# A change to a kernel

A Trainium2 kernel in raw Bass. Each change is traced through the code before it is run; then its result is given, and at the end why.

## The inputs

From the reference program:

~~~python
D_MODEL = 1024
BATCH = 1
SEQ = 512
DEPTH = 2
CHUNK = 64
D_FF = 2816
FFN_RES = 0.5
D_CONV = D_MODEL // 2
CONV_A_WIDTH = 31
N_HEADS_B = 8
HEAD_DIM = 64
D_ATTN = N_HEADS_B * HEAD_DIM
Q_BLOCK = 128
CONV_C_WIDTH = 3
D_SHORT = D_MODEL
N_EVEN = (DEPTH + 1) // 2
N_ODD = DEPTH // 2
D_IN_EVEN = 2 * D_CONV + 3 * D_ATTN + N_HEADS_B
D_IN_ODD = 3 * D_SHORT
EPS = 1e-6
kernel_name = "hybrid_conformer_fox_shortconv_trunk"
_drawn_inputs = setup_inputs
def setup_inputs(seed: int = 0) -> dict:
    key = jax.random.key(seed)
    ks = iter(jax.random.split(key, 32))
    f32 = jnp.float32
    def nrm(shape, fan_in):
        return jax.random.normal(next(ks), shape, f32) * (fan_in ** -0.5)
    def gain(shape):
        return 1.0 + 0.02 * jax.random.normal(next(ks), shape, f32)
    return {
        "x": jax.random.normal(next(ks), (BATCH, SEQ, D_MODEL), f32),
        "ffn1_norm": gain((DEPTH, D_MODEL)),
        "ffn1_w_gate": nrm((DEPTH, D_MODEL, D_FF), D_MODEL),
        "ffn1_w_up": nrm((DEPTH, D_MODEL, D_FF), D_MODEL),
        "ffn1_w_down": nrm((DEPTH, D_FF, D_MODEL), D_FF),
        "mix_norm": gain((DEPTH, D_MODEL)),
        "ffn2_norm": gain((DEPTH, D_MODEL)),
        "ffn2_w_gate": nrm((DEPTH, D_MODEL, D_FF), D_MODEL),
        "ffn2_w_up": nrm((DEPTH, D_MODEL, D_FF), D_MODEL),
        "ffn2_w_down": nrm((DEPTH, D_FF, D_MODEL), D_FF),
        "ev_w_in": nrm((N_EVEN, D_MODEL, D_IN_EVEN), D_MODEL),
        "ev_b_f": jax.random.uniform(next(ks), (N_EVEN, N_HEADS_B), f32, 1.0, 5.0),
        "ev_conv_w": nrm((N_EVEN, CONV_A_WIDTH, D_CONV), CONV_A_WIDTH),
        "ev_conv_b": 0.01 * jax.random.normal(next(ks), (N_EVEN, D_CONV), f32),
        "ev_conv_norm": gain((N_EVEN, D_CONV)),
        "ev_q_norm": gain((N_EVEN, HEAD_DIM)),
        "ev_k_norm": gain((N_EVEN, HEAD_DIM)),
        "ev_w_out": nrm((N_EVEN, D_CONV + D_ATTN, D_MODEL), D_CONV + D_ATTN),
        "od_w_in": nrm((N_ODD, D_MODEL, D_IN_ODD), D_MODEL),
        "od_conv_w": nrm((N_ODD, CONV_C_WIDTH, D_SHORT), CONV_C_WIDTH),
        "od_w_out": nrm((N_ODD, D_SHORT, D_MODEL), D_SHORT),
    }
def setup_inputs(seed=0):
    import zlib
    import numpy as np
    out = dict(_drawn_inputs(seed))
    spreads = {}
    factors = {'ffn1_norm': 3.495,
     'ffn2_norm': 4.824,
     'ev_conv_b': 5.274,
     'ev_conv_norm': 4.657,
     'ev_q_norm': 8.0,
     'ev_k_norm': 8.0}
    for name, (base, spread) in spreads.items():
        noise = np.random.default_rng([zlib.crc32(name.encode()), seed]).standard_normal(out[name].shape)
        drawn = base * np.exp(spread * noise) if base else spread * noise
        out[name] = __import__('jax').numpy.asarray(drawn.astype(out[name].dtype))
    for name, factor in factors.items():
        out[name] = (out[name] * factor).astype(out[name].dtype)
    return out
~~~

## The kernel

This version passes the check below. Parts that the changes do not touch are left out, as marked.

~~~python
import math
from contextlib import ExitStack
import concourse.bass as bass
from concourse import mybir
P = 128
BANKS = 8
EPS = 1e-6
MASKED = -1.0e30
class Phase:
    def __init__(self, kind, units, row_tiles, **more):
        self.kind, self.units, self.row_tiles = kind, units, row_tiles
        self.groups = units // 4
        self.norm = more.get("norm")
# ... lines 14 to 21 left out
    for n, ph in enumerate(phases):
        ph.unit0, ph.pair0, ph.act0, ph.h0, ph.pair_end = unit, pair, gate_act, h, pair
# ... lines 24 to 33 left out
def trunk(nc, t_in, out):
# ... lines 35 to 37 left out
    _, S, D = x_in.shape
    FF = t_in["ffn1_w_gate"].shape[2]
    CONV = t_in["ev_conv_w"].shape[2]
    TAPS = t_in["ev_conv_w"].shape[1]
    TAPS_C = t_in["od_conv_w"].shape[1]
    HEADS = t_in["ev_b_f"].shape[1]
    HD = t_in["ev_q_norm"].shape[1]
    ATT = HEADS * HD
    KD, KF, TB = D // P, FF // P, S // P
    CB, AB = CONV // P, ATT // P
    HALF = KF // 2
# ... lines 49 to 58 left out
    phases = plan(
        swiglu("ffn1", 0, 0, 1)
        + [Phase("pair", 2 * CB, KD, norm=1, gate="sigmoid", weights=(even_in, CONV, even_in, 0)),
           Phase("qk", QK, KD, norm=1, weights=(even_in, 2 * CONV)),
           Phase("v", KD // 2, KD, norm=1, weights=(even_in, 2 * CONV + 2 * ATT)),
           Phase("out", 2 * KD, CB, next_norm=2, source="cat", weights=w["ev_w_out"])]
# ... lines 65 to 71 left out
    A_GATE, VP, A_OUT = phases[2], phases[4], phases[5]
    LAST = phases[-1]
    base = -(-nc.sbuf_base // 64) * 64
    end = [base]
    def room(nbytes):
        at = end[0]
        end[0] += -(-nbytes // 32) * 32
        return at
    def at(name, shape, dt, offset):
        return nc.alloc_sbuf_tensor_at(name, shape, dt, offset=offset)
    def own(name, shape, dt=f32):
        return at(name, shape, dt, room(4 * math.prod(shape[1:])))
    ROW = 4 * S
    SLOT = P * HALF
    x = own("x", [P, KD, S])
    XG = room(2 * KD * ROW)
    xg_hi, xg_lo = at("xg_hi", [P, KD, S], f32r, XG), at("xg_lo", [P, KD, S], f32r, XG + KD * ROW)
    H = room(2 * KF * ROW)
# ... lines 90 to 92 left out
    rstd = own("rstd", [P, S])
    GATE, ACTED, SCALED, HID = room(2 * ROW), room(2 * ROW), room(ROW), room(ROW)
    gate = at("gate", [P, 2, S], f32, GATE)
    acted = at("acted", [P, 2, S], f32, ACTED)
    scaled = at("scaled", [P, S], f32, SCALED)
# ... lines 98 to 104 stand in the diff
    GAINS = 6 * KD
    GAIN_COL = [(n % 3 * 2 + n // 3) * KD for n in range(6)]
    FIRST = 2 * KD
    V_CB, V_CN, V_OD = GAINS, GAINS + CB, GAINS + 2 * CB
    V_Q = V_OD + TAPS_C * KD
    NVEC = V_Q + 2
    vec = own("vec", [P, NVEC])
    conv_w = own("conv_w", [P, TAPS * CB])
# ... lines 113 to 125 stand in the diff
    q_hi, q_lo = at("q_hi", [P, AB, S], f32r, H), at("q_lo", [P, AB, S], f32r, H + AB * ROW)
    k_hi, k_lo = at("k_hi", [P, AB, S], f32r, H + 2 * AB * ROW), at("k_lo", [P, AB, S], f32r, H + 3 * AB * ROW)
    VAT = H + 4 * AB * ROW
    v_hi, v_lo = at("v_hi", [P, TB, ATT], f32r, VAT), at("v_lo", [P, TB, ATT], f32r, VAT + TB * ATT * 4)
    wf_hi, wf_lo = at("wf_hi", [P, KD, P], f32r, VAT), at("wf_lo", [P, KD, P], f32r, VAT + KD * P * 4)
# ... lines 131 to 136 left out
    assert AIN + CB * ROW <= H + 2 * KF * ROW
    a_mean, a_log, a_rough, a_corr = (at(name, [P, S], f32, AIN + n * ROW)
                                       for n, name in enumerate(("a_mean", "a_log", "a_rough", "a_corr")))
    a_act = [at(f"a_act{b}", [P, S], f32, off)
# ... lines 141 to 160 stand in the diff
              for c in range(2)] for par in range(2)]
    pt_lo = [[at(f"pt_lo{par}{c}", [P, HALF_ROWS[c], WIDE], f32r,
# ... lines 163 to 174 left out
    DVE_TILES, ACT_TILES = [0, 2], [1, 3]
# ... lines 176 to 182 left out
    CUM_AT = 6
# ... lines 184 to 204 left out
    def raws(ap):
        return ap.bitcast(f32)
    with ExitStack() as ctx:
        bank = [ctx.enter_context(nc.psum_tensor(f"bank{i}", [P, S], f32)) for i in range(BANKS)]
        def sem(name):
            return ctx.enter_context(nc.semaphore(name))
# ... lines 211 to 213 left out
        vec_arrived, conv_arrived, wf_arrived = sem("vec_arrived"), sem("conv_arrived"), sem("wf_arrived")
# ... lines 215 to 220 left out
        x_turned = sem("x_turned")
        x_new, xhi_ready, xlo_ready = sem("x_new"), sem("xhi_ready"), sem("xlo_ready")
        sq_ready, sq_added, sq_cleared = sem("sq_ready"), sem("sq_added"), sem("sq_cleared")
        log_ready = sem("log_ready")
        ssq_done, mean_ready, root_ready, rstd_ready = (
            sem("ssq_done"), sem("mean_ready"), sem("root_ready"), sem("rstd_ready"))
        gate_scaled, gate_acted, gate_ready, pair_out = (
            sem("gate_scaled"), sem("gate_acted"), sem("gate_ready"), sem("pair_out"))
        hhi_ready, hlo_ready = sem("hhi_ready"), sem("hlo_ready")
        step = sem("step")
        wf_cleared, wfhi_ready, wflo_ready, f_done = (
            sem("wf_cleared"), sem("wfhi_ready"), sem("wflo_ready"), sem("f_done"))
# ... lines 233 to 244 stand in the diff
        scores_done, max_ready, exp_done = sem("scores_done"), sem("max_ready"), sem("exp_done")
        probs_turned, pthi_ready, ptlo_ready, pv_done = (
            sem("probs_turned"), sem("pthi_ready"), sem("ptlo_ready"), sem("pv_done"))
        ohi_ready, olo_ready = sem("ohi_ready"), sem("olo_ready")
        conv_done, a_sq, a_added, a_sum = sem("conv_done"), sem("a_sq"), sem("a_added"), sem("a_sum")
        am_ready, ar_ready = sem("am_ready"), sem("ar_ready")
        a_scaled, a_acted, ahi_ready, alo_ready = (
            sem("a_scaled"), sem("a_acted"), sem("ahi_ready"), sem("alo_ready"))
        conv3_step, conv3_done, y_gated = sem("conv3_step"), sem("conv3_done"), sem("y_gated")
        y_out, yhi_ready, ylo_ready = sem("y_out"), sem("yhi_ready"), sem("ylo_ready")
# ... lines 255 to 260 stand in the diff
            if ph.kind == "v":
                return tensor[:, slot, 0:2 * ATT].rearrange("p (k n) -> p k n", k=2)
            return tensor[:, slot, 0:ph.row_tiles * P].rearrange("p (k n) -> p k n", k=ph.row_tiles)
        @block.sync
        def _(sp):
            def load(ph, g, u):
                if isinstance(ph.weights, tuple) and ph.kind == "pair":
                    gw, gc, uw, uc = ph.weights
                    src, c0 = (gw, gc) if u % 2 == 0 else (uw, uc)
                    rows = src.rearrange("(k p) n -> p k n", p=P)
                    src = rows[:, :, bass.ds(c0 + (g * 2 + u // 2) * P, P)]
                elif ph.kind == "resid" and ph.row_tiles == HALF:
                    rows = ph.weights.rearrange("(k p) n -> p k n", p=P)
                    k0 = (u % 2) * HALF
                    src = rows[:, k0:k0 + HALF, bass.ds((g * 2 + u // 2) * P, P)]
                elif ph.kind == "out":
                    tile, k0 = out_unit(g, u)
                    src = ph.weights.rearrange("(k p) n -> p k n", p=P)[:, k0:k0 + CB, tile * P:(tile + 1) * P]
# ... lines 279 to 291 left out
            def load_vectors():
# ... lines 293 to 298 left out
                sp.dma_start(vec_rows[V_OD - FIRST:V_Q - FIRST, :],
                              t_in["od_conv_w"][0].rearrange("t (k p) -> (t k) p", p=P)).then_inc(vec_arrived, 16)
                for n, name in enumerate(("ev_q_norm", "ev_k_norm")):
                    for half in range(2):
                        row = V_Q + n - FIRST
                        sp.dma_start(vec_rows[row:row + 1, half * HD:(half + 1) * HD], t_in[name])\
                            .then_inc(vec_arrived, 16)
                sp.dma_start(conv_rows[:, :], t_in["ev_conv_w"][0].rearrange("t (b p) -> (t b) p", p=P))\
                    .then_inc(conv_arrived, 16)
# ... lines 308 to 314 stand in the diff
                sp.dma_start(x_rows[:, :, cols], x_in[0].rearrange("(t p) d -> p t d", p=P)[:, :, cols])\
                    .then_inc(x_arrived[i], 16)
                if i == 0:
                    load(phases[0], 0, 0)
# ... lines 319 to 333 left out
        def _(pool):
# ... lines 335 to 340 stand in the diff
            pool.memset(head_sel[:, :, :], 0.0).then_inc(sel_ready, 1)
            pool.wait_ge(sel_ready, 1)
            for t in range(QK):
                for half in range(2):
# ... lines 345 to 347 left out
            pool.memset(raws(mask_r[:, :]), 0.0).then_inc(mask_cleared, 1)
            pool.wait_ge(mask_cleared, 1)
            pool.affine_select(out=mask_r[:, P:2 * P], in_=raws(mask_r[:, P:2 * P]), compare_op=ALU.is_ge,
                               fill=MASKED, base=0, pattern=[[-1, P]], channel_multiplier=1).then_inc(sel_ready, 1)
# ... lines 352 to 398 left out
            for ph in phases:
# ... lines 400 to 412 left out
                if ph is A_GATE:
# ... lines 414 to 417 left out
                    for n in range(2):
                        for half in range(2):
                            view = head_fan[n][:, half::2, :].rearrange("r j (a c) -> r j a c", a=2)
                            pool.affine_select(out=view, in_=view, compare_op=ALU.not_equal, fill=1.0,
                                               base=-2 * (half * AB + n * AB // 2),
                                               pattern=[[-2, AB // 2], [-1, 2], [0, HD]], channel_multiplier=1)\
                                .then_inc(fan_ready, 1)
# ... lines 425 to 442 stand in the diff
                    for par in range(2):
                        for pt in (pt_hi[par], pt_lo[par]):
                            for c in range(2):
                                pool.memset(raws(pt[c][:, HALF_ROWS[c] - 1, 0:P]), 0.0).then_inc(pt_cleared, 1)
                    pool.wait_ge(ssq_done, 2)
                    for t in range(STEPS):
# ... lines 449 to 455 left out
                        if t in A_SQ[1:]:
# ... lines 457 to 460 left out
                            first = sq[:, 0, :] if b == 1 else sq_sum[:, :]
# ... lines 462 to 470 left out
        def _(act):
            act.dma_start(first_rows[:, :], t_in["ffn1_norm"].rearrange("l (k p) -> (l k) p", p=P))\
                .then_inc(first_arrived, 16)
            def split_hi(ph, g, u):
# ... lines 475 to 484 left out
                else:
# ... lines 486 to 491 stand in the diff
                    act.wait_ge(sq_added, j + (KD * norm - 1))
                one = bass.ds(j, 1)
                act.activation(xg_hi[:, one, :], x[:, one, :], ACT.Copy, scale=vec[:, bass.ds(j + GAIN_COL[norm], 1)])\
                    .then_inc(xhi_ready, 1)
                act.activation(sq[:, half:half + 1, :], x[:, one, :], ACT.Square).then_inc(sq_ready, 1)
            logs = [0]
            def norm_root(ready, n, mean, out_log, out_rough, done):
                logs[0] += 1
                act.wait_ge(ready, n)
# ... lines 501 to 506 stand in the diff
                    for u in range(4):
                        f, par = g * 2 + u // 2, u // 2
                        if not (first and u in (1, 2)):
                            split_hi(ph, g, u + 2)
# ... lines 511 to 519 stand in the diff
                        if u % 2 == 0 and ph.gate != "none":
                            func = ACT.Silu if ph.gate == "silu" else ACT.Sigmoid
                            act.wait_ge(gate_scaled, f + (ph.pair0 + 1))
                            if not first:
                                act.wait_ge(gate_ready, f + (ph.pair0 - 1))
# ... lines 525 to 527 left out
                        if u % 2 == 1 and ph.gate == "silu":
                            act.wait_ge(pair_out, f + (ph.pair0 + 1))
# ... lines 530 to 611 left out
            def attention(ph):
                for t in range(STEPS):
# ... lines 614 to 651 left out
                    if t == A_ROOT:
                        norm_root(am_ready, 1, a_mean[:, :], a_log[:, :], a_rough[:, :], ar_ready)
# ... lines 654 to 665 stand in the diff
                    pair(ph)
                elif ph.kind == "resid":
# ... lines 668 to 675 left out
                elif ph.kind == "qk":
# ... lines 677 to 680 left out
                    for i in range(ph.units):
# ... lines 682 to 685 left out
                        act.activation(qk_sq_at[i % 4], qk_raw[:, i, :], ACT.Square).then_inc(qk_sq, 1)
                        if i == 1:
                            act.wait_ge(lf_abs, 1)
                            act.activation(lf[2][:, :], lf[1][:, :], ACT.Exp, scale=-1.0).then_inc(lf_exp, 1)
                            act.wait_ge(lf_exp, 1)
# ... lines 691 to 710 stand in the diff
                    qk_high(3)
                    conv_taps(ACT_TAPS_V[2])
                    split_hi(ph, 0, 3)
                    for n in range(AB, QK):
# ... lines 715 to 727 left out
        def _(dve):
            links = [0]
            def link(instruction):
                links[0] += 1
                instruction.then_inc(step, 1)
                dve.wait_ge(step, links[0])
# ... lines 734 to 749 left out
            def xg_low(j, norm):
                dve.wait_ge(xhi_ready, j + (KD * norm + 1))
                one = bass.ds(j, 1)
                dve.scalar_tensor_tensor(xg_lo[:, one, :], x[:, one, :], vec[:, bass.ds(j + GAIN_COL[norm], 1)],
                                         raws(xg_hi[:, one, :]), ALU.mult, ALU.subtract).then_inc(xlo_ready, 1)
            def invert(mean, rough_, corr_, out_):
                link(dve.tensor_tensor(corr_, rough_, rough_, ALU.mult))
                link(dve.scalar_tensor_tensor(corr_, corr_, -0.5, mean, ALU.mult, ALU.mult))
                return dve.scalar_tensor_tensor(out_, corr_, 1.5, rough_, ALU.add, ALU.mult)
# ... lines 759 to 785 left out
            def pair(ph):
                def group(g):
                    first = isinstance(g, int) and g == 0
                    for u in range(4):
# ... lines 790 to 797 stand in the diff
                            split_lo(ph, g, 4)
                        if first and u == 3 and ph is phases[0]:
                            dve.wait_ge(vec_turned, 2)
                            dve.tensor_copy(vec[:, FIRST:NVEC], bank[7][:, 0:NVEC - FIRST]).then_inc(vec_ready, 1)
                            dve.tensor_copy(conv_w[:, :], bank[7][:, P:P + TAPS * CB]).then_inc(vec_ready, 1)
                        if first and u == 0:
                            dve.wait_ge(ssq_done, ph.norm + 1)
# ... lines 805 to 889 left out
            def qk_low(n):
# ... lines 891 to 893 left out
                dve.scalar_tensor_tensor(lo[:, t % AB, :], qk_nrm[:, n % 2, :], qk_gain[:, t // AB:t // AB + 1],
                                         raws(hi[:, t % AB, :]), ALU.mult, ALU.subtract).then_inc(qklo_ready, 1)
            heads = slice(0, 2 * HEADS)
            def head_mean(n):
                dve.wait_ge(qk_sum, AB * n)
# ... lines 899 to 906 stand in the diff
                    dve.tensor_scalar(a_mean[:, :], bank[3][:, :], 1.0 / CONV, EPS, ALU.mult, ALU.add)\
# ... lines 908 to 914 left out
            def attention(ph):
# ... lines 916 to 942 left out
                for t in range(STEPS):
# ... lines 944 to 961 left out
                    for par in range(2):
                        j = every(t, OUT_AT + par, TB, AB)
                        if j is not None:
                            p0 = par * HD
                            dve.wait_ge(ohi_ready, 2 * j + par + 1)
                            dve.tensor_tensor(cat_lo[p0:p0 + HD, CB + j, :], bank[6 + par][p0:p0 + HD, :],
                                              raws(cat_hi[p0:p0 + HD, CB + j, :]), ALU.subtract).then_inc(olo_ready, 1)
# ... lines 969 to 973 left out
            dve.tensor_copy(vec[:, 0:FIRST], bank[7][:, 0:FIRST]).then_inc(first_ready, 1)
# ... lines 975 to 987 stand in the diff
                    pair(ph)
# ... lines 989 to 992 left out
                elif ph.kind == "single":
                    for i in range(ph.units):
# ... lines 995 to 999 left out
                        dve.tensor_tensor(hid[:, :], bank[i % 4][:, :], c_out[:, i, :], ALU.mult).then_inc(y_out, 1)
# ... lines 1001 to 1003 left out
                elif ph.kind == "qk":
                    dve.wait_ge(col_done, 1)
                    dve.tensor_copy(rstd_col[:, :].unsqueeze(2),
                                    bank[4][:, :].rearrange("p (t c) -> p t c", t=TB)[:, :, 0:1]).then_inc(col_ready, 1)
# ... lines 1008 to 1017 stand in the diff
                        if i == 3:
                            dve.wait_ge(lf_log, 1)
                            link(dve.scalar_tensor_tensor(lf[1][:, :], lf[0][:, :], 0.0, lf[3][:, :], ALU.min,
                                                          ALU.subtract))
                            link(dve.memset(lf[2][:, :], 1.0))
                            dve.tensor_tensor_scan(cum[:, :], lf[2][:, :], lf[1][:, :], 0.0, ALU.mult, ALU.add)\
                                .then_inc(cum_ready, 1)
# ... lines 1025 to 1039 stand in the diff
        def _(pe):
            def product(dst, a, b, start, stop):
                pe.matmul(dst, a[0], b[0], start=start, stop=False)
# ... lines 1043 to 1046 left out
            def run_groups(ph, group):
                peeled = 2 if ph is LAST else 1
                for g in range(min(peeled, ph.groups)):
                    group(g)
                if ph.groups > peeled:
# ... lines 1052 to 1058 stand in the diff
                    if before:
                        before(k)
                    if wait_x:
                        pe.wait_ge(xlo_ready, KD * ph.norm + k + 1)
                    last = product(bank[u][:, :], (wh[:, k, :], wl[:, k, :]), (xg_hi[:, k, :], xg_lo[:, k, :]),
                                   k == 0, k == KD - 1)
                last.then_inc(unit_done, 1)
            def pair(ph):
                def group(g):
                    first = isinstance(g, int) and g == 0
# ... lines 1069 to 1076 stand in the diff
                                last = product(bank[5][:, :], (wf_hi[:, k, :], wf_lo[:, k, :]),
                                               (xg_hi[:, k, :], xg_lo[:, k, :]), k == 0, k == KD - 1)
                            last.then_inc(f_done, 1)
                        if first and u == 1 and ph is phases[0]:
                            pe.wait_ge(first_ready, 1)
                            pe.wait_ge(vec_arrived, 16 * 9)
                            pe.transpose(bank[7][:, 0:NVEC - FIRST], vec_rows[:, :],
                                         ident[0:NVEC - FIRST, 0:NVEC - FIRST]).then_inc(vec_turned, 1)
# ... lines 1085 to 1106 stand in the diff
                    pe.wait_ge(wlo_ready, 1)
            def resid(ph):
# ... lines 1109 to 1111 left out
                def group(g):
                    first = isinstance(g, int) and g == 0
                    for u in range(4):
                        pe.wait_ge(wlo_ready, g * 4 + (ph.unit0 + u + 1))
                        wh, wl = weights(ph, u)
                        j, half, part = g * (4 // per_tile) + u // per_tile, (u // per_tile) % 2, u % per_tile
# ... lines 1118 to 1162 left out
            def attention():
                def scores(t):
                    qb = Q_ORDER[t % TB]
                    n, j = max((qb + 1) * P, WIDE), t // TB
                    qs, c0 = slice(qb * P, (qb + 1) * P), max(qb - 1, 0) * P
# ... lines 1168 to 1175 left out
                    for h, rows, dst in both:
                        pe.matmul(dst[:, 0:n], q_hi[rows, j, qs], k_hi[rows, j, 0:n], start=True, stop=False)
                    for h, rows, dst in both:
                        pe.matmul(dst[:, 0:n], q_hi[rows, j, qs], k_lo[rows, j, 0:n], start=False, stop=False)
# ... lines 1180 to 1189 stand in the diff
                def turn(t):
                    if t == 0:
                        pe.wait_ge(qk_scaled, QK)
                    for i in (2 * t, 2 * t + 1):
# ... lines 1194 to 1197 left out
                        for kb in range(n):
                            last = pe.transpose(bank[4 + i % 2][:, kb * P:(kb + 1) * P],
# ... lines 1200 to 1251 left out
            for ph in phases:
# ... lines 1253 to 1283 left out
                elif ph.kind == "v":
                    for u in range(ph.units):
                        pe.wait_ge(wlo_ready, ph.unit0 + u + 1)
                        wh, wl = weights(ph, u)
                        for tb in range(TB):
# ... lines 1289 to 1291 left out
                            for k in range(2):
                                kk = 2 * u + k
                                last = product(bank[tb][:, :], (xg_hi[:, kk, ts], xg_lo[:, kk, ts]),
                                               (wh[:, k, :], wl[:, k, :]), kk == 0, kk == KD - 1)
                            if tb == TB - 1:
                                last.then_inc(unit_done, 1)
                            elif u == ph.units - 1:
                                last.then_inc(v_done, 1)
                            if (u, tb) in ((0, 0), (0, 1)):
# ... lines 1301 to 1308 stand in the diff
        "ev_k_norm", "ev_w_out", "od_w_in", "od_conv_w", "od_w_out"]
def kernel(**inputs):
# ... lines 1311 to 1314 left out
    arrays, t_in = {}, {}
    for name in _INS:
        a = np.ascontiguousarray(inputs[name])
        arrays[f"in_{name}"] = a
        t_in[name] = nc.dram_tensor(f"in_{name}", a.shape, mybir.dt.from_np(a.dtype), kind="ExternalInput").ap()
# ... lines 1320 to 1322 left out
~~~

## The check

Each version is built for the chip and then run in the instruction-level simulator with its race detector on. The run must end, and the outputs must be finite and agree with the reference within bounds. A version can fail by a data race, a semaphore race, a deadlock, NaN or inf, wrong values, a read of memory that it has not written, or a refusal by the build. The simulator fills memory that was never written with NaN and refuses most reads of bytes that still belong to an earlier tile.

## Change 1, to the kernel above

~~~diff
--- before.py
+++ after.py
@@ -98,7 +98,7 @@
     hid = at("hid", [P, S], f32, HID)
     sq = own("sq", [P, 2, S])
     sq_sum = own("sq_sum", [P, S])
-    cum = own("cum", [HEADS, S])
+    cum = own("cum", [P, S])
     WIDE = 2 * P
     ident, ones = own("ident", [P, P]), own("ones", [P, P])
     ident_r, mask_r = own("ident_r", [P, P], f32r), own("mask_r", [P, P + WIDE], f32r)
@@ -113,13 +113,14 @@
     qk_gain = own("qk_gain", [P, 2])
     head_sel = own("head_sel", [P, QK, 2 * HEADS])
     wf_raw = own("wf_raw", [P, KD, HEADS])
-    b_f = own("b_f", [HEADS, 1])
+    b_f, lo_row = own("b_f", [P, 1]), own("lo_row", [P, 1])
     rstd_col = own("rstd_col", [P, TB])
     neg_max = own("neg_max", [P, HEADS * TB])
     row_sum, row_inv = own("row_sum", [P, HEADS * TB]), own("row_inv", [P, HEADS * TB])
     mean_sq, log_mean = at("mean_sq", [P, S], f32, GATE), at("log_mean", [P, S], f32, GATE + ROW)
     rough, corr = at("rough", [P, S], f32, ACTED), at("corr", [P, S], f32, ACTED + ROW)
     x_rows = at("x_rows", [P, TB, D], f32, H)
+    TURN_BANKS = (4, 5, 1, 2, 3)
     first_rows = at("first_rows", [FIRST, P], f32, H + TB * D * 4)
     vec_rows = at("vec_rows", [NVEC - FIRST, P], f32, H + TB * D * 4 + 4 * P)
     conv_rows = at("conv_rows", [TAPS * CB, P], f32, H + TB * D * 4 + 8 * P)
@@ -141,20 +142,21 @@
              for b, off in enumerate((SCALED, HID, AIN + 2 * ROW, AIN + 3 * ROW))]
     assert HID == SCALED + ROW
     NORM_AT = H + (AB + 2) * ROW
-    h_rough, h_corr = at("h_rough", [2 * HEADS, S], f32, NORM_AT), at("h_corr", [2 * HEADS, S], f32, NORM_AT + ROW)
+    h_rough = at("h_rough", [2 * HEADS, S], f32, NORM_AT)
     h_mean, h_log = (at(name, [2 * HEADS, S], f32, H + (2 * AB + 2 + n) * ROW)
                       for n, name in enumerate(("h_mean", "h_log")))
     head_rstd = [at(f"head_rstd{n}", [2 * HEADS, S], f32, H + (4 * AB - 2 + n) * ROW)
                  for n in range(2)]
     head_fan = [at(f"head_fan{n}", [2 * HEADS, AB, P], f32, off) for n, off in enumerate((VAT + 2 * KD * P * 4, AIN))]
     qk_nrm = at("qk_nrm", [P, 2, S], f32, ACTED)
-    lf = [at(f"lf{i}", [HEADS, S], f32, H + (AB + i) * ROW) for i in range(4)]
+    lf = [at(f"lf{i}", [P, S], f32, H + (AB + i) * ROW) for i in range(4)]
     NPROD = 4
     tap_prod = at("tap_prod", [P, NPROD, S], f32, CAT + CB * ROW)
     qk_sq_at = [sq[:, 0, :], sq[:, 1, :]] + [
         at(f"qk_sq{n}", [P, S], f32, VAT + 2 * KD * P * 4 + (2 + n) * ROW)[:, :] for n in range(2)]
     row_sel = at("row_sel", [P, HEADS, P], f32r, GATE)
-    cum_r, ncum_r = at("cum_r", [P, S], f32r, SCALED), at("ncum_r", [P, S], f32r, HID)
+    row_add = at("row_add", [P, HEADS, P // 2], f32r, HID)
+    cum_r = at("cum_r", [P, S], f32r, SCALED)
     HALF_ROWS = [TB, TB // 2]
     PT = [XG + 2 * sum(HALF_ROWS) * WIDE * 4 * par for par in range(2)]
     pt_hi = [[at(f"pt_hi{par}{c}", [P, HALF_ROWS[c], WIDE], f32r, PT[par] + c * 2 * TB * WIDE * 4)
@@ -233,12 +235,15 @@
         col_done, col_ready = sem("col_done"), sem("col_ready")
         lf_abs, lf_exp, lf_log, cum_ready = (
             sem("lf_abs"), sem("lf_exp"), sem("lf_log"), sem("cum_ready"))
-        cum_cleared, cumhi_ready, cumlo_ready = sem("cum_cleared"), sem("cumhi_ready"), sem("cumlo_ready")
+        cumhi_ready, cumlo_ready = sem("cumhi_ready"), sem("cumlo_ready")
+        bf_cleared, lorow_step = sem("bf_cleared"), sem("lorow_step")
         a_rstd, conv_moved, v_done = sem("a_rstd"), sem("conv_moved"), sem("v_done")
         inv_ready, probs_ready = sem("inv_ready"), sem("probs_ready")
         pt_cleared = sem("pt_cleared")
+        radd_step = sem("radd_step")
         fan_ready, rsel_ready, rsel_step = sem("fan_ready"), sem("rsel_ready"), sem("rsel_step")
         qk_out, qk_sq, qk_sum = sem("qk_out"), sem("qk_sq"), sem("qk_sum")
+        head_rough = sem("head_rough")
         qk_mean, qk_root, qk_rstd, qk_fanned = sem("qk_mean"), sem("qk_root"), sem("qk_rstd"), sem("qk_fanned")
         qk_scaled, qkhi_ready, qklo_ready = sem("qk_scaled"), sem("qkhi_ready"), sem("qklo_ready")
         vhi_ready, vlo_ready = sem("vhi_ready"), sem("vlo_ready")
@@ -255,6 +260,8 @@
         out_turned, out_staged = sem("out_turned"), sem("out_staged")
         out_sent = [sem(f"out_sent{i}") for i in range(2)]
         block = ctx.enter_context(nc.Block())
+        def gate_cols(tensor):
+            return tensor[:, :, :].rearrange("p k (r c) -> p k r c", r=4)[:, :, :, 0:HEADS]
         def out_unit(g, u):
             return g % 2 * 4 + u, CB if g < 2 else 0
         def unit_view(ph, tensor, slot):
@@ -308,7 +315,9 @@
                 sp.dma_start(wf_raw[:, :, :],
                               even_in.rearrange("(k p) n -> p k n", p=P)[:, :, 2 * CONV + 3 * ATT:])\
                     .then_inc(wf_arrived, 16)
-                sp.dma_start(b_f[:, :], t_in["ev_b_f"].rearrange("o h -> h o")).then_inc(wf_arrived, 16)
+                sp.wait_ge(bf_cleared, 1)
+                for r in range(0, P, P // 4):
+                    sp.dma_start(b_f[r:r + HEADS, :], t_in["ev_b_f"].rearrange("o h -> h o")).then_inc(wf_arrived, 16)
             QD = D // len(x_arrived)
             for i in range(len(x_arrived)):
                 cols = slice(i * QD, (i + 1) * QD)
@@ -335,6 +344,12 @@
             pool.memset(ident[:, :], 0.0).then_inc(consts_ready, 1)
             pool.memset(ones[:, :], 1.0).then_inc(consts_ready, 1)
             pool.memset(sq_sum[:, :], 0.0).then_inc(sq_cleared, 1)
+            pool.memset(b_f[:, :], 0.0).then_inc(bf_cleared, 1)
+            pool.memset(lo_row[:, :], 0.0).then_inc(lorow_step, 1)
+            pool.wait_ge(lorow_step, 1)
+            for r in range(P // 4, P, P // 2):
+                pool.memset(lo_row[r:r + P // 4, :], 1.0).then_inc(lorow_step, 1)
+            pool.wait_ge(lorow_step, 3)
             pool.wait_ge(consts_ready, 2)
             pool.affine_select(out=ident[:, :], in_=ident[:, :], compare_op=ALU.not_equal, fill=1.0, base=0,
                                pattern=[[-1, P]], channel_multiplier=1).then_inc(consts_ready, 1)
@@ -425,18 +440,21 @@
                     pool.wait_ge(fan_ready, 6)
                     pool.wait_ge(rstd_ready, 2)
                     pool.wait_ge(gate_acted, ph.act0 + CB)
+                    pool.wait_ge(pair_out, ph.pair0 + CB)
                     pool.memset(raws(row_sel[:, :, :]), 0.0).then_inc(rsel_step, 1)
+                    pool.memset(raws(row_add[:, :, :]), 0.0).then_inc(radd_step, 1)
                     for n, off in enumerate(range(0, P, 32)):
+                        sign = 1.0 if n % 2 == 0 else -1.0
                         pool.wait_ge(rsel_step, n + 1)
-                        done = rsel_ready if off == P - 32 else rsel_step
                         pool.affine_select(out=row_sel[:, :, :], in_=raws(row_sel[:, :, :]), compare_op=ALU.not_equal,
-                                           fill=1.0, base=-off, pattern=[[-1, HEADS], [0, P]],
-                                           channel_multiplier=1).then_inc(done, 1)
+                                           fill=sign, base=-off, pattern=[[-1, HEADS], [0, P]],
+                                           channel_multiplier=1).then_inc(rsel_ready if n == 3 else rsel_step, 1)
+                        pool.wait_ge(radd_step, n + 1)
+                        pool.affine_select(out=row_add[:, :, :], in_=raws(row_add[:, :, :]), compare_op=ALU.not_equal,
+                                           fill=-sign, base=-off, pattern=[[-1, HEADS], [0, P // 2]],
+                                           channel_multiplier=1).then_inc(rsel_ready if n == 3 else radd_step, 1)
                     for n in range(QK):
                         add_taps(ACT_TAPS_QK[n])
-                        if n == CUM_AT - 1:
-                            pool.memset(raws(cum_r[:, :]), 0.0).then_inc(cum_cleared, 1)
-                            pool.memset(raws(ncum_r[:, :]), 0.0).then_inc(cum_cleared, 1)
                 if ph is VP:
                     add_taps(sum(ACT_TAPS_V))
                     pool.wait_ge(unit_done, ph.unit0 + ph.units)
@@ -486,6 +504,14 @@
                     act.wait_ge(w_arrived[u % 4], g * 16 + 16 * (i // 4 + 1))
                     act.wait_ge(unit_done, g * 4 + (i - 1))
                 act.activation(w_hi[:, u % 2, 0:n], raw[:, u % 4, 0:n], ACT.Copy).then_inc(whi_ready, 1)
+            def first_x(j):
+                src = bank[TURN_BANKS[j % len(TURN_BANKS)]][:, :]
+                act.wait_ge(x_turned, j + 1)
+                act.activation(xg_hi[:, j, :], src, ACT.Copy, scale=vec[:, j + GAIN_COL[0]:j + GAIN_COL[0] + 1])\
+                    .then_inc(xhi_ready, 1)
+                if j >= 2:
+                    act.wait_ge(sq_added, j - 1)
+                act.activation(sq[:, j % 2, :], src, ACT.Square).then_inc(sq_ready, 1)
             def new_x(j, half, norm):
                 act.wait_ge(x_new, j + (KD * norm + 1))
                 if not isinstance(j, int) or KD * norm + j >= 2:
@@ -501,6 +527,10 @@
                 act.activation(out_log, mean, ACT.Ln).then_inc(log_ready, 1)
                 act.wait_ge(log_ready, logs[0])
                 act.activation(out_rough, out_log, ACT.Exp, scale=-0.5).then_inc(done, 1)
+            def head_root(n):
+                norm_root(qk_mean, n, h_mean[:, :], h_log[:, :], h_rough[:, :], head_rough)
+                act.wait_ge(head_rough, n)
+                act.activation(bank[4 + n][0:2 * HEADS, :], h_rough[:, :], ACT.Square).then_inc(qk_root, 1)
             def pair(ph):
                 def group(g):
                     first = isinstance(g, int) and g == 0
@@ -511,9 +541,10 @@
                         if first and u == 1:
                             split_hi(ph, g, 4)
                         if ph is A_GATE and first and u == 3:
-                            act.wait_ge(wf_arrived, 32)
+                            act.wait_ge(wf_arrived, 16 * 5)
                             act.wait_ge(wf_cleared, 2)
-                            act.activation(wf_hi[:, :, 0:HEADS], wf_raw[:, :, :], ACT.Copy).then_inc(wfhi_ready, 1)
+                            act.activation(gate_cols(wf_hi), wf_raw[:, :, :].unsqueeze(2).broadcast_to([P, KD, 4, HEADS]),
+                                           ACT.Copy).then_inc(wfhi_ready, 1)
                         if first and u == 0:
                             norm_root(mean_ready, ph.norm + 1, mean_sq[:, :], log_mean[:, :], rough[:, :], root_ready)
                             split_hi(ph, g, 3)
@@ -654,12 +685,10 @@
             act.wait_ge(consts_ready, 3)
             act.activation(ident_r[:, :], ident[:, :], ACT.Copy).then_inc(identr_ready, 1)
             act.wait_ge(first_ready, 1)
-            new_x(0, 0, 0)
+            first_x(0)
             split_hi(phases[0], 0, 0)
-            new_x(1, 1, 0)
-            with act.Fori(1, KD // 2) as g:
-                for half in range(2):
-                    new_x(g * 2 + half, half, 0)
+            for j in range(1, KD):
+                first_x(j)
             split_hi(phases[0], 0, 1)
             for ph in phases:
                 if ph.kind == "pair":
@@ -691,20 +720,17 @@
                             act.activation(lf[3][:, :], lf[2][:, :], ACT.Ln, bias=1.0).then_inc(lf_log, 1)
                         if i == CUM_AT:
                             act.wait_ge(cum_ready, 1)
-                            act.wait_ge(cum_cleared, 2)
-                            for r in range(0, P, HD):
-                                act.activation(cum_r[r:r + HEADS, :], cum[:, :], ACT.Copy).then_inc(cumhi_ready, 1)
-                                act.activation(ncum_r[r:r + HEADS, :], cum[:, :], ACT.Copy, scale=-1.0)\
-                                    .then_inc(cumhi_ready, 1)
+                            act.wait_ge(gate_ready, A_GATE.pair0 + CB)
+                            act.activation(cum_r[:, :], cum[:, :], ACT.Copy).then_inc(cumhi_ready, 1)
                         if i == AB + 1:
-                            norm_root(qk_mean, 1, h_mean[:, :], h_log[:, :], h_rough[:, :], qk_root)
+                            head_root(1)
                         conv_taps(ACT_TAPS_QK[i])
                 elif ph.kind == "v":
                     act.wait_ge(qgain_ready, 2)
                     qk_high(0)
                     qk_high(1)
                     conv_taps(ACT_TAPS_V[0])
-                    norm_root(qk_mean, 2, h_mean[:, :], h_log[:, :], h_rough[:, :], qk_root)
+                    head_root(2)
                     qk_high(2)
                     split_hi(ph, 0, 2)
                     conv_taps(ACT_TAPS_V[1])
@@ -790,8 +816,9 @@
                         f, half = g * 2 + u // 2, u // 2
                         if ph is A_GATE and not first and u == 0:
                             dve.wait_ge(wfhi_ready, 1)
-                            dve.tensor_tensor(wf_lo[:, :, 0:HEADS], wf_raw[:, :, :], raws(wf_hi[:, :, 0:HEADS]),
-                                              ALU.subtract).then_inc(wflo_ready, 1)
+                            dve.tensor_tensor(gate_cols(wf_lo),
+                                              wf_raw[:, :, :].unsqueeze(2).broadcast_to([P, KD, 4, HEADS]),
+                                              raws(gate_cols(wf_hi)), ALU.subtract).then_inc(wflo_ready, 1)
                         if not (first and u in (1, 2)):
                             split_lo(ph, g, u + 2)
                         if first and u == 1:
@@ -899,8 +926,11 @@
                 dve.tensor_scalar(h_mean[:, :], bank[6][heads, :], 1.0 / HD, EPS, ALU.mult, ALU.add)\
                     .then_inc(qk_mean, 1)
             def head_invert(n):
+                square = bank[4 + n][heads, :]
                 dve.wait_ge(qk_root, n)
-                invert(h_mean[:, :], h_rough[:, :], h_corr[:, :], head_rstd[n - 1][:, :]).then_inc(qk_rstd, 1)
+                link(dve.scalar_tensor_tensor(square, square, -0.5, h_mean[:, :], ALU.mult, ALU.mult))
+                dve.scalar_tensor_tensor(head_rstd[n - 1][:, :], square, 1.5, h_rough[:, :], ALU.add, ALU.mult)\
+                    .then_inc(qk_rstd, 1)
             def conv_norm(t):
                 if t == A_SUM + 1:
                     dve.wait_ge(a_sum, 1)
@@ -975,13 +1005,16 @@
             for j in range(KD + 1):
                 if j < KD:
                     dve.wait_ge(x_turned, j + 1)
-                    dve.tensor_copy(x[:, j, :], bank[4 + j % 2][:, :]).then_inc(x_new, 1)
+                    dve.tensor_copy(x[:, j, :], bank[TURN_BANKS[j % len(TURN_BANKS)]][:, :]).then_inc(x_new, 1)
                 if j == 2:
                     split_lo(phases[0], 0, 0)
                 if j:
                     if j == 1:
                         dve.wait_ge(first_ready, 1)
-                    xg_low(j - 1, 0)
+                    dve.wait_ge(xhi_ready, j)
+                    dve.scalar_tensor_tensor(xg_lo[:, j - 1, :], bank[TURN_BANKS[(j - 1) % len(TURN_BANKS)]][:, :],
+                                             vec[:, j - 1 + GAIN_COL[0]:j + GAIN_COL[0]], raws(xg_hi[:, j - 1, :]),
+                                             ALU.mult, ALU.subtract).then_inc(xlo_ready, 1)
             split_lo(phases[0], 0, 1)
             for ph in phases:
                 if ph.kind == "pair":
@@ -1008,10 +1041,12 @@
                     for i in range(ph.units):
                         dve.wait_ge(unit_done, ph.unit0 + i + 1)
                         dve.tensor_tensor(qk_raw[:, i, :], bank[i % 4][:, :], rstd[:, :], ALU.mult).then_inc(qk_out, 1)
+                        if i == AB + 2:
+                            head_invert(1)
                         split_lo(ph, i // 4, i % 4 + 2)
                         if i == 0:
                             dve.wait_ge(f_done, 1)
-                            link(dve.tensor_tensor(lf[2][:, :], bank[5][0:HEADS, :], rstd[0:HEADS, :], ALU.mult))
+                            link(dve.tensor_tensor(lf[2][:, :], bank[5][:, :], rstd[:, :], ALU.mult))
                             link(dve.tensor_scalar(lf[0][:, :], lf[2][:, :], b_f[:, 0:1], None, ALU.add))
                             dve.scalar_tensor_tensor(lf[1][:, :], lf[0][:, :], -1.0, lf[0][:, :], ALU.mult, ALU.max)\
                                 .then_inc(lf_abs, 1)
@@ -1025,15 +1060,11 @@
                         if i == AB + 1:
                             head_mean(1)
                         if i == QK - 1:
-                            dve.wait_ge(cumhi_ready, 2 * (P // HD))
-                            for r in range(32, P, HD):
-                                dve.tensor_tensor(cum_r[r:r + HEADS, :], cum[:, :], raws(cum_r[0:HEADS, :]),
-                                                  ALU.subtract).then_inc(cumlo_ready, 1)
-                                dve.tensor_tensor(ncum_r[r:r + HEADS, :], raws(cum_r[0:HEADS, :]), cum[:, :],
-                                                  ALU.subtract).then_inc(cumlo_ready, 1)
+                            dve.wait_ge(lorow_step, 3)
+                            dve.wait_ge(cumhi_ready, 1)
+                            dve.scalar_tensor_tensor(cum_r[:, :], cum[:, :], lo_row[:, 0:1], raws(cum_r[:, :]),
+                                                     ALU.mult, ALU.subtract).then_inc(cumlo_ready, 1)
                         conv_taps(TAPS_QK[i])
-                        if i == AB + 2:
-                            head_invert(1)
                 elif ph.kind == "v":
                     attention(ph)
         @block.tensor
@@ -1052,7 +1083,7 @@
                     with pe.Fori(peeled, ph.groups) as g:
                         group(g)
             def projection(ph, g, u, wait_x=False, before=None):
-                if before is None:
+                if before is not turn_in:
                     pe.wait_ge(wlo_ready, g * 4 + (ph.unit0 + u + 1))
                 wh, wl = weights(ph, u)
                 for k in range(KD):
@@ -1069,8 +1100,10 @@
                     for u in range(4):
                         if not first:
                             pe.wait_ge((gate_scaled, pair_out)[u % 2], g * 2 + (ph.pair0 + u // 2 - 1))
-                        projection(ph, g, u, wait_x=first and u == 0,
-                                   before=turn_in if first and u == 0 and ph is phases[0] else None)
+                        hook = None
+                        if first and ph is phases[0] and u < 2:
+                            hook = (turn_in, late_squares)[u]
+                        projection(ph, g, u, wait_x=first and u == 0, before=hook)
                         if ph is A_GATE and not first and u == 2:
                             pe.wait_ge(wflo_ready, 1)
                             for k in range(KD):
@@ -1085,22 +1118,29 @@
                             pe.wait_ge(conv_arrived, 16)
                             pe.transpose(bank[7][:, P:P + TAPS * CB], conv_rows[:, :],
                                          ident[0:TAPS * CB, 0:TAPS * CB]).then_inc(vec_turned, 1)
-                        if first and u == 0:
-                            pe.wait_ge(sq_added, KD * (ph.norm + 1))
-                            pe.matmul(bank[6][:, :], ones[:, :], sq_sum[:, :], start=True, stop=True)\
-                                .then_inc(ssq_done, 1)
+                        if first and u == 0 and ph is not phases[0]:
+                            sum_squares(ph)
                 run_groups(ph, group)
+            def sum_squares(ph):
+                pe.wait_ge(sq_added, KD * (ph.norm + 1))
+                pe.matmul(bank[6][:, :], ones[:, :], sq_sum[:, :], start=True, stop=True).then_inc(ssq_done, 1)
+            def late_squares(k):
+                if k == 2:
+                    sum_squares(phases[0])
             def turn_x(j):
-                if j >= 2:
-                    pe.wait_ge(x_new, j - 1)
+                n = len(TURN_BANKS)
+                if j >= n:
+                    pe.wait_ge(x_new, j - n + 1)
+                    pe.wait_ge(sq_ready, j - n + 1)
+                    pe.wait_ge(xlo_ready, j - n + 1)
                 if j % (KD // len(x_arrived)) == 0:
                     pe.wait_ge(x_arrived[j // (KD // len(x_arrived))], 16)
                 for tb in range(TB):
-                    last = pe.transpose(bank[4 + j % 2][:, tb * P:(tb + 1) * P], x_rows[:, tb, j * P:(j + 1) * P],
+                    last = pe.transpose(bank[TURN_BANKS[j % n]][:, tb * P:(tb + 1) * P], x_rows[:, tb, j * P:(j + 1) * P],
                                         ident[:, :])
                 last.then_inc(x_turned, 1)
             def turn_in(k):
-                for j in ((0, 1, 2) if k == 0 else (k + 2,)):
+                for j in ((0, 1, 2, 3) if k == 0 else (k + 3,)):
                     if j < KD:
                         turn_x(j)
                 if k == 0:
@@ -1180,10 +1220,11 @@
                     for h, rows, dst in both:
                         pe.matmul(dst[:, 0:n], q_lo[rows, j, qs], k_hi[rows, j, 0:n], start=False, stop=False)
                     for h, rows, dst in both:
-                        pe.matmul(dst[:, 0:n], row_sel[rows, h, :], ncum_r[rows, 0:n], start=False, stop=False)
+                        pe.matmul(dst[:, 0:n], row_sel[rows, h, :], cum_r[rows, 0:n], start=False, stop=False)
                     for h, rows, dst in both:
-                        pe.matmul(dst[:, 0:n].rearrange("p (k c) -> p k c", c=P), cum_r[rows, qs],
-                                  row_sel[rows, h:h + 1, :].broadcast_to([HD, n // P, P]), start=False, stop=False)
+                        pe.matmul(dst[:, 0:n].rearrange("p (k c) -> p k c", c=P // 2), cum_r[rows, qs],
+                                  row_add[rows, h:h + 1, :].broadcast_to([HD, 2 * n // P, P // 2]),
+                                  start=False, stop=False)
                     for h, rows, dst in both:
                         pe.matmul(dst[:, c0:c0 + WIDE], ident_r[:, :], mask_r[:, P - m0:P - m0 + WIDE],
                                   start=False, stop=True).then_inc(scores_done, 1)
@@ -1301,8 +1342,8 @@
                                 head_sum(QK - 2 + tb)
                             elif (u, tb) in V_FANS:
                                 fan(2 + V_FANS.index((u, tb)))
-                    pe.wait_ge(cumlo_ready, 2 * (P // HD))
-                    pe.wait_ge(rsel_ready, 1)
+                    pe.wait_ge(cumlo_ready, 1)
+                    pe.wait_ge(rsel_ready, 2)
                     attention()
 _INS = ["x", "ffn1_norm", "ffn1_w_gate", "ffn1_w_up", "ffn1_w_down", "mix_norm", "ffn2_norm", "ffn2_w_gate",
         "ffn2_w_up", "ffn2_w_down", "ev_w_in", "ev_b_f", "ev_conv_w", "ev_conv_b", "ev_conv_norm", "ev_q_norm",
~~~

### Trace

1. Inventory, in diff order.
- `cum` becomes `[P, S]`. `b_f` becomes `[P, 1]` and `lo_row` is new. `TURN_BANKS = (4, 5, 1, 2, 3)`.
- `h_corr` goes, `lf` becomes `[P, S]`, `row_add` sits at HID, and `ncum_r` goes.
- Semaphores: `cum_cleared` goes; `bf_cleared`, `lorow_step`, `radd_step`, `head_rough` come.
- `gate_cols` gives four column groups. SP issues four `b_f` DMAs.
- Pool: `lo_row`, `b_f`, signed `row_sel`, `row_add`, and a wait on `pair_out`.
- ACT: `first_x` reads PSUM. `head_root` writes bank 5 or 6. The gate weights and `cum_r` are widened.
- DVE: widened `wf_lo`, `head_invert` through PSUM and earlier, the turn-in from PSUM, widened logits, one `cum_r` operation.
- PE: `late_squares`, a five-bank turn, new bias matmuls, wait counts 1 and 2.

2. Space and aliasing. A `[8, S]` tensor already takes 2048 bytes on each partition, so `cum` and `lf` do not grow. `lo_row` adds one 32-byte room. `row_add` is 8*64*4 = 2048 bytes, exactly the ROW at HID. `cum_r` keeps SCALED. A full-partition tensor beside an `lf` row would already have met its first eight partitions. Growth is negligible.

3. `b_f` and `lo_row`. Pool clears all of `b_f` and increments `bf_cleared`; SP waits for 1 and then writes rows 0-7, 32-39, 64-71, 96-103. `wf_arrived` totals 16 + 4*16 = 80, and ACT waits for `16 * 5`, the full total, so no partial DMA count can satisfy it. DVE reads `b_f` after `f_done`, which follows `wlo`, `wfhi` and that wait. `lo_row` is cleared (1), then set at 32-63 and 96-127 (2, 3); the DVE waits for 3.

4. Gate weights. `gate_cols` views 128 columns as 4 by 32 and keeps 8, so the views have free dims 8, 4, 8. The Trainium skill's page on scalar operands gives the tensor-tensor layout three 3-D patterns, and its SBUF page keeps partitions apart from the element steps; three free dims fit. Input step 0 is a repeated read only. The clear is in hidden lines, behind `wf_cleared` 2; the old matmul already read all 128 columns. Bank 5 rows outside the groups give zero logits; their cumulative sum is about -0.69*512 = -355, finite.

5. Is the sign right? `cum_r = cum * lo_row - hi`. Rows 0-31 and 64-95 hold -hi; the others hold cum - hi = lo. `row_sel` carries +1 at offsets 0 and 64, -1 at 32 and 96: the product is -hi - lo = -cum[k]. `row_add` carries the opposite: hi + lo = +cum[q]. Each 64-row half has one of each. The target becomes n/64 blocks of 64 columns, with `2 * n // P` repeats: n = 256 gives 4, n = 512 gives 8. The shapes and values agree.

6. Selector counts. `rsel_step` is 1 after the memset, then 2, 3, 4; the n = 3 trip waits for 4 and increments `rsel_ready`. `radd_step` runs identically. PE waits `rsel_ready` 2, so both final writes are required. Is HID free? Pool waits `pair_out` at `pair0 + CB`, the last DVE product. Any earlier silu readers lie before that in DVE and ACT order. The exact A_GATE body is hidden.

7. `cum_r`. The Pool memset is gone, so does ACT overwrite live `scaled`? It waits `cum_ready` and `gate_ready` at `A_GATE.pair0 + CB`, all CB pairs. ACT writes all 128 rows, so nothing stays unwritten. DVE waits `cumhi_ready` 1 and rewrites in place; PE waits `cumlo_ready` 1. Later reuse of HID and SCALED by `a_act` had the same last reader, the bias matmuls before `scores_done`.

8. Turn-in. Tiles 0..7 use banks 4, 5, 1, 2, 3, 4, 5, 1. At k = 0 PE turns 0-3, at k = 1 tile 4, at k = 2 tile 5. Tile 5 needs `x_new`, `sq_ready`, `xlo_ready` >= 1; tile 7 at k = 4 needs 3, which is tile 2, the previous owner of bank 1. `xlo_ready` includes the `xhi_ready` it waited for, so all four readers are covered. DVE needs `x_turned` 6 only at j = 5, after publishing xlo 4; no cycle appears. Pool's squares keep the two-slot rule `sq_added >= j - 1`.

9. Projection u = 1 writes bank 1. Can ACT's Square of tile 7 still be reading it? `xlo_ready` 8 does not cover that Square, and `late_squares` waits only at k = 2. However, `if before is not turn_in` makes u = 1 wait `wlo_ready` 2. That needs `split_hi(phases[0], 0, 1)`, which ACT issues after `first_x(7)`; ACT is strict FIFO and the increment is on completion. Banks 2 and 3 are covered too.

10. ssq at u = 1. DVE waits `ssq_done` in pair u = 0, after having issued `split_lo` for units 0 and 1. PE therefore reaches k = 2 of u = 1 without help from DVE. Bank 6 is apart from the open group in bank 1. Other norms still sum at u = 0.

11. Concurrent reads. After `x_turned` j + 1, ACT's Copy and DVE's `tensor_copy` may read one bank together; the DVE subtract may meet ACT's Square likewise. The Trainium skill's PSUM page says that ACT and DVE reads of one bank and quadrant collide on hardware. No printed line orders them. For values and for ordinary race ordering these are read-read pairs; whether the simulator flags them is not shown. This remains the main exposure.

12. `head_root(1)` writes bank 5 rows 0-15 in fp32, a legal width. The logits in bank 5 were read before `lf_abs`, on which ACT waited. `head_root(2)` writes bank 6 after `qk_mean` 2, so the sum has been read. Each DVE operation has one PSUM input, and the first is linked before the second. The formula rough*(1.5 - 0.5*mean*rough^2) is kept. The fan banks are hidden; a fan of the same half needs `qk_rstd`.

13. Earlier `head_invert(1)` at i = 6 waits for ACT's i = 5, which needs `qk_mean` 1 from DVE i = 5 and `qk_out` 6, both already issued. Unit 7's `split_lo` went out at i = 5. No cycle shows.

14. Weighing. Arithmetic, counts and write orderings close. The possible fault met first is the shared-bank read of step 11, a B only if read pairs are judged; hidden fan banks rank behind. The riskiest new write is projection u = 1 into bank 1, closed by the `wlo_ready` wait. The forecast is a pass, with that reservation.

Verdict before the run: it passes the check (chance of passing: 70 in 100).

### Result

The version failed with a data race.

~~~text
PsumBankConflict: PSUM bank conflict (core 0): Activation READ(bank4) and the earlier DVE READ(bank4) both use PSUM bank 4, partitions 0-31, and nothing orders them: the earlier instruction is DVE instruction #2 and engine Activation is only synchronized with DVE instructions through #1.
Prior Instruction I-3090 : DVE TensorCopy wait:S[x_turned]>=1 out=[dt.float32@x_49_set:[[4096, 128], [1, 512]]] in=[dt.float32@bank4_set:[[512, 128], [1, 512]]]  update:S[x_new]++1
Current Instruction I-1410 : ACT Activation wait:S[x_turned]>=1 out=[dt.float32r@xg_hi_50_set:[[4096, 128], [1, 512]]] in=[dt.float32@bank4_set:[[512, 128], [1, 512]], 0, dt.float32@vec_69_set:[[82, 128], [1, 1]], 0] func=ActivationFunctionType.Copy  update:S[xhi_ready]++1
~~~

## Trying a fix

Step 11 found this fault. I-3090 is the turn-in `dve.tensor_copy` of tile 0, I-1410 the Copy of `first_x(0)`; both wait only for `x_turned` 1 and read bank 4. The step's second pair, Square against the DVE subtract, needs the same order.

~~~diff
--- before.py
+++ after.py
@@ -1006,4 +1006,5 @@
                 if j < KD:
                     dve.wait_ge(x_turned, j + 1)
+                    dve.wait_ge(sq_ready, j + 1)
                     dve.tensor_copy(x[:, j, :], bank[TURN_BANKS[j % len(TURN_BANKS)]][:, :]).then_inc(x_new, 1)
                 if j == 2:
~~~

`sq_ready` at j + 1 comes after ACT's Copy and Square of tile j, so the DVE copy and the later subtract both follow them. `first_x` waits for no DVE tile copy, and PE has turned tiles 0 to 3 before it needs xlo 0, so no cycle appears. Pool's square additions are likely free of DVE waits. The larger risk is a second fault in the hidden fan banks beside `head_root`, or in the gate views. Chance of passing: 77 in 100.

The patched version passed the check.

The run confirms that one wait puts DVE's copy and subtract behind both ACT reads of a tile; the version was not run on a chip. The patch cures the fault, keeps the PSUM-fed `first_x`, and gives up the overlap of the two engines on a tile. ACT does depend on DVE through PE, at tile 5 for one: that tile's turn waits for `x_new` 1, which now needs `sq_ready` 1. Tile 0's Square gives that count without tile 5, so this path closes no cycle. The forecast's Pool and fan-bank remarks rested on left-out lines; the gate views themselves are printed.

## Why change 1 failed

The rule that decides the case is on the Trainium skill's PSUM page: two engines may not use one bank and 32-partition quadrant at once, two reads included. A shared wait on PE's write orders each reader after PE, and neither reader against the other.

Before the change, ACT's first activations of the `x` tiles went through `new_x`, which waited for `x_new` and read SBUF `x`, and `xg_low` read `x` too. DVE's copy was then the turn bank's only reader.

A chip would be harmed if the reads overlap: the page measured ScalarE-read with VectorE-read raising `PSUM_COLLISION` on 20/20 executes, mostly with wrong data. This kernel was not run on a chip.

The trace in hindsight. Step 11 found the exact pair and then discounted it: "For values and for ordinary race ordering these are read-read pairs; whether the simulator flags them is not shown." It assumed that read pairs might not be judged. The PSUM page counts reads against reads as a collision, and the step itself stated "No printed line orders them." Tile 0 already meets it, so it deserved the verdict.

Step 8 correctly shows that the four readers finish before PE reuses a bank, but that says nothing about the readers against each other. Step 14 repeats the discount and names projection u = 1 as the riskiest new write, which step 9 had closed. Its secondary doubt, the fan banks, lies beside `head_root` and `head_invert`, which the patched version keeps unchanged, so no fault showed there. Step 4's -0.69*512 is about -353; -355 needs the unrounded logarithm, and nothing hangs on it.

To carry over. When a change brings a second engine, reading or writing, to a PSUM bank and quadrant that another engine uses, look for semaphore waits that order the two accesses against each other. Here both were reads, and a shared wait on the PE write left them free to collide. Guards on the bank's reuse do not order its readers.
